# A change to a kernel

A Trainium2 kernel in raw Bass. Each change is traced through the code before it is run; then its result is given, and at the end why.

## The inputs

From the reference program:

~~~python
D_MODEL = 2048
BATCH = 1
SEQ = 256
DEPTH = 2
GRID_W = 64
HEAD_DIM = 128
A_HEADS = 8
A_KV_HEADS = 2
B_HEADS = 4
B_Q_LORA = 512
B_KV_LORA = 256
B_NOPE = 128
B_ROPE = 64
B_V = 128
C_HEADS = 4
WIN_ROWS = 8
WIN_COLS = 16
D_MIX = A_HEADS * HEAD_DIM + B_HEADS * B_V + C_HEADS * HEAD_DIM
Q_BLOCK = 128
ROPE_THETA = 10000.0
NORM_EPS = 1e-6
IN_SPLITS = (
    A_HEADS * HEAD_DIM,
    A_KV_HEADS * HEAD_DIM,
    A_KV_HEADS * HEAD_DIM,
    A_HEADS * HEAD_DIM,
    B_Q_LORA,
    B_KV_LORA,
    B_ROPE,
    B_HEADS * B_V,
    C_HEADS * HEAD_DIM,
    C_HEADS * HEAD_DIM,
    C_HEADS * HEAD_DIM,
    C_HEADS * HEAD_DIM,
)
D_IN = sum(IN_SPLITS)
DEPTH_2 = 1
MIX_WIDTH = D_MODEL
NSA_HEAD_DIM = 64
NSA_HEADS = (MIX_WIDTH // 2) // NSA_HEAD_DIM
NSA_KV_HEADS = max(1, NSA_HEADS // 4)
NSA_GROUP = NSA_HEADS // NSA_KV_HEADS
NSA_WIDTH = NSA_HEADS * NSA_HEAD_DIM
NSA_KV_WIDTH = NSA_KV_HEADS * NSA_HEAD_DIM
CMP_LEN = 32
CMP_STRIDE = 16
CMP_HIDDEN = 128
EPS = 1e-6
def setup_inputs(seed=0):
    out = dict(first_inputs(seed))
    for name, value in second_inputs(seed + 1).items():
        if name != "x":
            out[name + "_2"] = value
    return out
def setup_inputs(seed=0):
    import zlib
    import numpy as np
    out = dict(_drawn_inputs(seed))
    spreads = {}
    factors = {'b_q_norm': 2.673,
     'b_ada_2': 7.85,
     'g_norm_mix_2': 8.0,
     'g_norm_ffn_2': 26.553,
     'g_norm_final_2': 8.058,
     'cmp_pe_k_2': 8.0,
     'cmp_pe_v_2': 43.693,
     'cmp_k_w1_2': 3.299,
     'cmp_k_w2_2': 3.147,
     'g_nsa_out_2': 64.0,
     'g_ret_out_2': 8.0,
     'peer_u_2': 2.669}
    for name, (base, spread) in spreads.items():
        noise = np.random.default_rng([zlib.crc32(name.encode()), seed]).standard_normal(out[name].shape)
        drawn = base * np.exp(spread * noise) if base else spread * noise
        out[name] = __import__('jax').numpy.asarray(drawn.astype(out[name].dtype))
    for name, factor in factors.items():
        out[name] = (out[name] * factor).astype(out[name].dtype)
    return out
~~~

## The kernel

This version passes the check below. Parts that the changes do not touch are left out, as marked.

~~~python
from contextlib import ExitStack
import numpy as np
import concourse.bass as bass
from concourse import mybir
P = 128
F32 = mybir.dt.float32
F32R = mybir.dt.float32r
F16 = mybir.dt.float16
U32 = mybir.dt.uint32
ALU = mybir.AluOpType
ACT = mybir.ActivationFunctionType
AX = mybir.AxisListType.X
SEQ, DM = 256, 2048
T = SEQ // P
KD = DM // P
LAYERS = 2
HD = 128
# ... lines 18 to 20 left out
NSA_HEADS, NSA_D = 16, 64
CMP_LEN, CMP_STRIDE = 32, 16
NCMP = (SEQ - CMP_LEN) // CMP_STRIDE + 1
RET_HEADS = 8
PEER_HEADS, KEYS, TOPK = 8, 128, 16
PAIRS = PEER_HEADS * TOPK
MODS = 6
R = 4
UNIT = 2048
TM_G, FM_G, LAT_G, WO_G = 6, 6, 1, 4
LAYER_G = TM_G + FM_G + LAT_G + WO_G
# ... lines 32 to 39 left out
PART = KEYS // PARTS
PART_G = PART // R
EXPERT_ORDER = ("U0", "U1", "V0", "U2", "V1", "U3", "V2", "V3")
G_OF = {name: G_EXP + i * PART_G for i, name in enumerate(EXPERT_ORDER)}
# ... lines 44 to 47 left out
BATCH = 8
# ... lines 49 to 62 left out
A_Q, A_K, A_V, B_CQ, C_V, B_CKV, B_KR, TM_W = 0, 1024, 1280, 1536, 2048, 2560, 2816, 3072
# ... lines 64 to 66 left out
T_BANKS = (4, 5, 6, 7, 2, 3, 4, 5)
TM2_BANKS = (4, 5, 6, 2, 4, 5, 6, 2)
WQ_BANKS = (4, 5, 6, 7, 0, 1, 2, 3)
EARLY = (8, 13)
TM_END = B_KR + 64 - (TM_G - 1) * 512
GATE_CHUNKS = 16
C_Q, C_K, FM_C = 16, 20, 24
# ... lines 74 to 119 left out
        self.eng, self.sem, self.base, self.n = eng, sem, 0, 0
# ... lines 121 to 130 left out
ACTS = WL + 2 * UNIT
# ... lines 132 to 134 left out
def block(nc, stream, ada, cond, small, const1, const2, decays, keys, nbr_bias, g_post, g_final, x, out):
    ctx = ExitStack()
    def sb(name, shape, dt=F32):
        return ctx.enter_context(nc.sbuf_tensor(name, shape, dt))
    def sem(name):
        return ctx.enter_context(nc.semaphore(name))
    with ctx:
        X = sb("X", [P, T, DM])
# ... lines 143 to 147 left out
        gsc = sb("gsc", [P, 2, KD])
# ... lines 149 to 169 left out
        ps = ctx.enter_context(nc.psum_tensor("ps", [P, 8, 512], F32))
        def area(at, *dims, buf=BIG):
            n = int(np.prod(dims))
            v = buf[:, at:at + n]
            if len(dims) == 1:
                return v
            names = "abcd"[:len(dims)]
            spec = "p (" + " ".join(names) + ") -> p " + " ".join(names)
            return v.rearrange(spec, **dict(zip(names, dims)))
# ... lines 179 to 181 left out
        ident, one, power = small_of("ident"), small_of("one"), small_of("pow")
        g_pre = small_of("g_pre", 4, KD)
        g_cq, g_ckv = small_of("b_qn", 2, 4), small_of("b_kvn", 2, 2)
        Xn = area(ACTS, T, DM)
# ... lines 186 to 188 left out
        PT = area(ACTS, T, TM_W)
        PF = area(ACTS + 6144, FM_C, SEQ)
        OT = PF[:, 0:KD, :]
        ROT, C1 = ACTS + 12288, ACTS + 14848
# ... lines 193 to 198 stand in the diff
        qn_heads, qp_heads = [q.rearrange("p t (h q) -> p t h q", h=2) for q in (qnT, qpT)]
        knT, kpT = area(WL + 2048, 4, SEQ), area(WL + 3072, SEQ)
        prob = [area(HH + 1024 * i, 2, T, SEQ) for i in range(2)]
# ... lines 202 to 259 left out
        ss2, rstd2 = stat[:, 0:2], stat[:, 2:4]
# ... lines 261 to 278 left out
        unit_done = sem("unit_done")
# ... lines 280 to 282 left out
        x_load = [sem(f"x_load{j}") for j in range(3)]
# ... lines 284 to 286 left out
        x_done, xb_done, xg_done, grow_done = sem("x_done"), sem("xb_done"), sem("xg_done"), sem("grow_done")
        gg_done, xg_sum = sem("gg_done"), sem("xg_sum")
        ysq_done, ylast_sq, yg_done = sem("ysq_done"), sem("ylast_sq"), sem("yg_done")
        tm_free, fm_free = sem("tm_free"), sem("fm_free")
        half_done, shaped, act_passed = sem("half_done"), sem("shaped"), sem("act_passed")
        sq_done, prs_done, xn_done = sem("sq_done"), sem("prs_done"), sem("xn_done")
        ht_full, ht_act, ht_dve = sem("ht_full"), sem("ht_act"), sem("ht_dve")
        mod_sum, mod_done = sem("mod_sum"), sem("mod_done")
        dve_step, pool_step = sem("dve_step"), sem("pool_step")
# ... lines 296 to 298 left out
        qpt_full, qpt_done = sem("qpt_full"), sem("qpt_done")
        s_full, nb_done, exp_done, p_ready = sem("s_full"), sem("nb_done"), sem("exp_done"), sem("p_ready")
# ... lines 301 to 306 stand in the diff
        gsc_done, kz_done, cin_done = sem("gsc_done"), sem("kz_done"), sem("cin_done")
        hid_done, kc_full, kc_done = sem("hid_done"), sem("kc_full"), sem("kc_done")
# ... lines 309 to 334 left out
        TM_N = TM_G + WO_G
# ... lines 336 to 339 left out
        N_U = N_WQ + WQ_G * R
# ... lines 341 to 343 left out
        def _(sp):
            sp.dma_start(ring[:, 0, :], stream[0]).then_inc(w_ready[0], 16)
            sp.dma_start(SM[:, :], small).then_inc(small_ready, 16)
            sp.dma_start(X[:, 0, :], x[0, 0:P, :]).then_inc(x_load[0], 16)
            for half in range(2):
                cols = slice(half * (DM // 2), (half + 1) * (DM // 2))
                sp.dma_start(X[:, 1, cols], x[0, P:2 * P, cols]).then_inc(x_load[1 + half], 16)
# ... lines 351 to 359 left out
            for g in (G_CMP + 1, G_CMP + 2):
                for s in range(R):
                    if s < 2:
                        sp.wait_ge(lo_done, g * R + (s + 1 - R))
                    else:
                        sp.wait_ge(unit_done, g * R + (s + 1 - R))
# ... lines 366 to 376 left out
            sp.wait_ge(unit_done, G_OF["V3"] * R)
            sp.dma_start(gfin, g_final).then_inc(gfin_ready, 16)
            for j in range(4):
# ... lines 380 to 382 left out
                sp.dma_start(out[0, t * P:(t + 1) * P, cols], X[:, t, cols]).then_inc(out_done, 16)
            sp.wait_ge(out_done, 16 * 4)
        @blk.tensor
        def _(pe):
            mm = pe.matmul
            def unit(g, s):
                pe.wait_ge(w_ready[s], 16 * (g + 1))
            def settle():
                pe.sem_inc(pe_passed, 1)
            def keep_awake(n, bank):
                for _ in range(n):
                    mm(ps[:, bank, 0:P], ident, ident, start=True, stop=True)
# ... lines 395 to 410 left out
            def rows_group(g, n, pair, cols=512, use=None, layer=None, after_first=None, place=(0, 1, 2, 3), begun=0, rest=(), between=None):
                if not begun:
                    pe.wait_ge(tm_free, n + 1)
                for s in range(R):
                    if s == 1:
                        for norm, part in rest:
                            transposed(norm, part)
                    if between is not None and s:
                        between(s)
                    if s or not begun:
                        if use is not None:
                            operand_part(use, s)
                        if layer is not None:
                            norm_part(layer, s)
                        split(g, s)
                    rows_slice(g, s, pair, cols, place, 0 if s else begun, 24).then_inc(unit_done, 1)
                    if after_first is not None and s == 0:
                        after_first()
            def up(g, c, n, use=None, halves=None, free=1):
                pe.wait_ge(fm_free, n + free)
# ... lines 431 to 445 left out
                for k in range(KD):
# ... lines 447 to 449 left out
                    last = mm(ps[:, 4 + c, 0:SEQ], wl[:, c % 2, k * P:(k + 1) * P], hh[:, k, :], start=False,
                              stop=(k == KD - 1), skip_group_check=True)
                last.then_inc(unit_done, 1)
            def prenorm(i, banks):
                for b in range(8):
                    if b % 2 == 0:
                        pe.wait_ge(xn_done, i * 8 + (b + 2))
                    for kk in range(2):
                        k = 2 * b + kk
                        for t in range(T):
# ... lines 460 to 481 stand in the diff
                        up(l * LAYER_G + i + TM_G, c, l * FM_C + i * R + c)
                pe.wait_ge(qk_ready, 2 * (l + 1))
                for b in range(5):
                    if b == 4:
                        pe.wait_ge(fm_free, (l + 1) * FM_C + R)
                    for half in range(2):
                        for t in range(T):
                            at = (2 * b + half) * HD
                            last = pe.transpose(ps[:, b, half * SEQ + t * P:half * SEQ + (t + 1) * P],
                                                PT[:, t, at:at + HD], ident)
# ... lines 492 to 500 left out
                def scores(j):
                    i, pair = j // 2, 2 * (j % 2)
# ... lines 503 to 527 left out
                last.then_inc(unit_done, 1)
# ... lines 529 to 533 left out
                last.then_inc(unit_done, 1)
# ... lines 535 to 545 left out
                last.then_inc(unit_done, 1)
# ... lines 547 to 554 left out
                last.then_inc(unit_done, 1)
# ... lines 556 to 565 left out
                for j in range(ROUNDS):
                    i, pair, buf = j // 2, 2 * (j % 2), j % 2
# ... lines 568 to 574 left out
                    if j == ROUNDS - 2:
                        pe.wait_ge(tm_free, l * TM_N + (TM_G + 1))
# ... lines 577 to 584 left out
                            pe.wait_ge(qpt_done, l + 1)
                            settle()
                        scores(j + 2)
# ... lines 588 to 593 stand in the diff
                    for hh2 in range(2):
                        h = pair + hh2
                        for kt in range(T):
                            v = (PT[:, kt, A_V + i * HD:A_V + (i + 1) * HD] if i < 2 else
                                 vB[:, kt, h * HD:(h + 1) * HD] if i == 2 else
                                 PT[:, kt, C_V + h * HD:C_V + (h + 1) * HD])
                            last = mm(ps[:, 6 + buf, hh2 * SEQ:(hh2 + 1) * SEQ], v, probT[buf][:, hh2, kt, :],
                                      start=(kt == 0), stop=(kt == 1))
# ... lines 602 to 608 stand in the diff
                for k in range(4 * part, 4 * part + 4):
                    for t in range(T):
                        last = mm(ps[:, 3 + 4 * t, 0:NGATE], hT[:, k, t * P:(t + 1) * P],
                                  c2("w_gate", KD, NGATE)[:, k, :], start=(k == 0), stop=(k == KD - 1))
                if part == 3:
# ... lines 614 to 623 stand in the diff
                if i == 1:
                    pe.wait_ge(gw_done, 1)
                rows_group(G_TM2 + i, N_TM2 + i, i % 2, use=None if i else LAYERS, between=None if i else between_first)
            def compress(w):
                pe.wait_ge(cin_done, w + 1)
                for u in range(2):
                    unit(G_CMP + w, 2 + u)
                    for j in range(16):
                        last = mm(ps[:, w, 0:4 * NCMP], ring[:, 2 + u, j * P:(j + 1) * P],
                                  cmp_in[w][:, :, 16 * u + j, :], start=(u == 0 and j == 0), stop=(u == 1 and j == 15))
                    last.then_inc(unit_done, 1)
            def compressed_keys():
                pe.wait_ge(hid_done, 1)
                mm(ps[:, 2, 0:4 * NCMP], c2("w2k"), hid[:, 0:4 * NCMP], start=True, stop=True).then_inc(kc_full, 1)
# ... lines 638 to 711 left out
            pe.wait_ge(fm_free, N_WQ + R - 1)
            for i in range(8):
# ... lines 714 to 734 left out
                else:
                    pe.wait_ge(fm_free, N_WQ + R)
# ... lines 737 to 752 left out
            def nsa_rows(c):
                for t in range(T):
                    src = onsa[:, t * NSA_HEADS + 2 * c:t * NSA_HEADS + 2 * c + 2, :].rearrange("p a b -> p (a b)")
# ... lines 756 to 855 left out
            def down_last(g):
                split(g, R - 1)
                b = (R - 1) % 2
                for n, (t, d) in enumerate(BANK_ORDER):
# ... lines 860 to 863 left out
                    last.then_inc(y_ready if n < 7 else unit_done, 1)
# ... lines 865 to 881 left out
            def down_half_last(g, c, p):
                split(g, c)
                for t in range(T):
# ... lines 885 to 891 left out
                    last.then_inc(unit_done if t else half_ready, 1)
            def down_half_unit(g, c, p, first, free=None):
                split(g, c)
                for i2 in range(2):
                    for t in range(T):
                        if t and not i2 and free is not None:
                            pe.wait_ge(fm_free, free)
# ... lines 899 to 904 left out
                last.then_inc(unit_done, 1)
            def down_halves(q):
                pe.wait_ge(g_used, (q + 1) * PART)
                for p in range(2):
# ... lines 909 to 911 left out
                    def slots(i, first=False, end=False):
                        for c in range(R):
# ... lines 914 to 917 left out
                            if begins and c == 1:
                                pe.wait_ge(fm_free, N_U + PARTS * PART + R)
# ... lines 920 to 936 left out
            pe.wait_ge(fm_free, N_WQ + WQ_G * R - 1 + R)
            pe.wait_ge(keys_ready, 16)
            key_scores(0, 0, 12)
            pe.wait_ge(fm_free, N_U + R)
# ... lines 941 to 962 left out
        def _(act):
            def f(o, i, func, **kw):
                return nc.scalar.activation(o, i, func, **kw)
            def square_sums():
                act.wait_ge(x_load[0], 16)
                f(Xn[:, 0, :], X[:, 0, :], ACT.Square, accum_out=ss2[:, 0:1]).then_inc(sq_done, 1)
                for half in range(2):
                    act.wait_ge(x_load[1 + half], 16)
                    cols = slice(half * (DM // 2), (half + 1) * (DM // 2))
                    f(Xn[:, 1, cols], X[:, 1, cols], ACT.Square, accum_out=xs[:, half:half + 1]).then_inc(sq_done, 1)
            def prenorm(i, use, scale, shift, banks, weights=None):
                for part in range(4):
# ... lines 975 to 985 left out
                    f(hh[:, 4 * part:4 * part + 4, :], hT[:, 4 * part:4 * part + 4, :], ACT.Copy).then_inc(hh_done, 1)
            def quarters(src):
                return [src[:, 4 * part:4 * part + 4, :] for part in range(4)]
            def high_operand(parts):
                for part in range(4):
                    f(hh[:, 4 * part:4 * part + 4, :], parts[part], ACT.Copy).then_inc(hh_done, 1)
            def high(g, c, free=False, cols=512, after=None):
                act.wait_ge(w_ready[c], 16 * (g + 1))
                if not free:
                    act.wait_ge(unit_done, g * R + (c - 1) if after is None else after)
                return f(blocks(wh[:, c % 2, :], cols), blocks(ring[:, c, :], cols), ACT.Copy)
            def next_high_halves(g, c):
                g, c = g + (c + 1) // R, (c + 1) % R
                act.wait_ge(unit_done, g * R + (c - 1))
                for half, signal in ((0, hi_half), (1, hi_done)):
                    cols = slice(half * (UNIT // 2), (half + 1) * (UNIT // 2))
                    if half == 0:
                        act.wait_ge(w_ready[c], 16 * (g + 1))
# ... lines 1004 to 1009 stand in the diff
                rows_out(dst, g, col, pair, cols)
            def rows_out(dst, g, col, pair, cols=512):
                act.wait_ge(unit_done, g * R + R)
                f(dst[:, :, bass.ds(col, cols)], ps[:, 2 * pair:2 * pair + 2, 0:cols], ACT.Copy).then_inc(tm_free, 1)
# ... lines 1014 to 1021 stand in the diff
            square_sums()
            for l in range(LAYERS):
                if l:
                    next_high(l * LAYER_G, 0, True)
                for b in range(8):
                    if b == 2 and l == 0:
                        next_high(l * LAYER_G, 0, True)
                    if b == 6:
                        next_high(l * LAYER_G, 1)
                    act.wait_ge(ht_full, l * 8 + (b + 1))
                    for k in (2 * b, 2 * b + 1):
                        ins = f(hh[:, k, :], ps[:, T_BANKS[b], (k % 2) * SEQ:(k % 2 + 1) * SEQ], ACT.Copy, scale=gcol[:, k:k + 1])
                    ins.then_inc(nh_done, 1)
                if l == 0:
                    act.wait_ge(cond_ready, 16)
# ... lines 1037 to 1054 stand in the diff
                    act.wait_ge(tr_full, 8 * l + (b + 1))
                    f(qkT[:, 2 * b:2 * b + 2, :], ps[:, b, :], ACT.Copy).then_inc(tr_done, 1)
                def exps(j):
                    i, buf = j // 2, j % 2
                    act.wait_ge(nb_done, ROUNDS * l + (j + 1))
                    scale = {0: HD ** -0.5, 1: HD ** -0.5, 2: (HD + 64) ** -0.5, 3: 1.0}[i]
                    for h in range(2):
                        for t in range(T):
                            o = prob[buf][:, h, t, :]
                            src = o if i == 3 else ps[:, 2 * buf + h, t * SEQ:(t + 1) * SEQ]
                            last = f(o, src, ACT.Exp, scale=scale, bias=nb[:, buf, 2 * h + t:2 * h + t + 1],
                                     accum_out=rs[:, buf, 2 * h + t:2 * h + t + 1])
                    last.then_inc(exp_done, 1)
                def transposed_out(j):
                    act.wait_ge(t_full, ROUNDS * l + (j + 1))
                    f(probT[j % 2], ps[:, 4:6, :], ACT.Copy).then_inc(pt_done, 1)
# ... lines 1071 to 1073 left out
                act.wait_ge(unit_done, gl * R + 1)
                f(qnT, ps[:, 4:6, :], ACT.Copy).then_inc(lat_done, 1)
                act.wait_ge(unit_done, gl * R + 3)
                f(knT, ps[:, 4:6, :], ACT.Copy).then_inc(lat_done, 1)
                act.wait_ge(unit_done, gl * R + 4)
                f(vB, ps[:, 6:8, :], ACT.Copy).then_inc(lat_done, 1)
                act.sem_inc(hi_done, R)
                gw0 = l * LAYER_G + (TM_G + FM_G + LAT_G)
                def high_heads(part):
                    at = 4 * PLACE[part]
                    f(hh[:, at:at + 4, :], OT[:, 4 * part:4 * part + 4, :], ACT.Copy).then_inc(hh_done, 1)
                for j in range(ROUNDS):
                    if j == 2:
                        high(gw0, 0).then_inc(hi_done, 1)
                    if j < ROUNDS - 2:
# ... lines 1089 to 1092 left out
                        if j == 2:
                            act.wait_ge(o_done, ROUNDS * l + 2)
                            act.sem_inc(act_passed, 1)
# ... lines 1096 to 1100 left out
                act.sem_inc(act_passed, 1)
                high_heads(1)
                act.wait_ge(t_full, ROUNDS * (l + 1))
                f(probT[1], ps[:, 4:6, :], ACT.Copy).then_inc(pt_done, 1)
# ... lines 1105 to 1108 left out
                for i in range(WO_G):
                    g = l * LAYER_G + (TM_G + FM_G + LAT_G + i)
                    for c in range(R):
                        if i or c:
                            next_high(g, c)
                        if i and c == 0:
                            act.wait_ge(tm_free, l * TM_N + (TM_G + i + 2))
# ... lines 1116 to 1128 left out
                act.wait_ge(unit_done, g * R + R)
                for t in range(T):
                    if t:
                        act.wait_ge(yg_done, 5 * l + 4)
                    f(lsquares[:, t, 0:512], ps[:, 2 + t, :], ACT.Square,
                      accum_out=ypart[:, t, WO_G - 1:WO_G]).then_inc(tm_free if t else ylast_sq, 1)
# ... lines 1135 to 1156 left out
            def chunk_high(chunk):
                g, c = fm2_unit(chunk)
                late = chunk - CMP_CHUNK
                high(g, c, after=(g - 1) * R + (c + 1) if 2 <= late < 6 else None).then_inc(hi_done, 3 if late in (1, 3) else 1)
            for j in range(FM2_C):
# ... lines 1162 to 1165 left out
                if j == CMP_CHUNK + 2:
                    act.wait_ge(unit_done, G_CMP * R + R)
                    f(hid[:, 0:4 * NCMP], ps[:, 0, 0:4 * NCMP], ACT.Gelu_apprx_tanh).then_inc(hid_done, 1)
                elif j == CMP_CHUNK + 4:
                    act.wait_ge(unit_done, (G_CMP + 1) * R + R)
# ... lines 1171 to 1212 left out
            def nsa_chunks(first):
                for c in range(first, first + 4):
                    act.wait_ge(ot_full, c // 2 + 1)
                    f(OT2[0][:, c, :], ps[:, 2 + (c // 2) % 2, (c % 2) * SEQ:(c % 2 + 1) * SEQ], ACT.Copy,
                      scale=c2("g_nsa")[:, c:c + 1]).then_inc(ot_done, 1)
# ... lines 1218 to 1263 left out
            def high_v(g, c, q):
                high(g, c)
                chunk = (g - G_OF[f"V{q}"]) * R + c
# ... lines 1267 to 1289 left out
            def up_quarter(q):
                g0, dst = G_OF[f"U{q}"], act_e[q % 2]
# ... lines 1292 to 1296 left out
                g, chunk, n0 = g0 + PART_G - 1, PART - R, N_U + q * PART
# ... lines 1298 to 1395 left out
        def _(pool):
# ... lines 1397 to 1423 left out
            for j in range(3):
                pool.wait_ge(x_load[j], 16)
# ... lines 1426 to 1438 left out
            for l in range(LAYERS):
# ... lines 1440 to 1446 left out
                pool.wait_ge(unit_done, l * (LAYER_G * R) + (TM_G + FM_G) * R)
                pool.sem_inc(pool_passed, 1)
# ... lines 1449 to 1452 left out
                pl.tensor_tensor(nb8, nb8, c1("nbr")[:, None, :].to_broadcast([P, 8, SEQ]), ALU.add).then_inc(bias_masked, 1)
                modulation(l_att + ADA_ATT // 2, 2)
                pool.wait_ge(o_done, ROUNDS * (l + 1))
                pool.sem_inc(pool_passed, 1)
# ... lines 1457 to 1467 left out
                pool.wait_ge(tm_free, l * TM_N + (TM_N + 2))
                pool.sem_inc(pool_passed, 1)
# ... lines 1470 to 1473 left out
                pool.sem_inc(pool_passed, 1)
                steps(pl.tensor_scalar(xsum3, xgpart[:, :, 3], 2.0 / DM, 0.0, ALU.mult, ALU.add))
                pool.wait_ge(gg_done, 8 * l + 8)
                pool.sem_inc(pool_passed, 1)
# ... lines 1478 to 1491 left out
                pl.tensor_tensor(rstd2, ms2, power[:, 0:T], ALU.pow).then_inc(prs_done, 1)
            pool.wait_ge(x_done, T * (LAYERS + 1))
# ... lines 1494 to 1497 left out
            pool.wait_ge(unit_done, G_FM2 * R + 1)
# ... lines 1499 to 1504 left out
            pool.wait_ge(unit_done, G_WO2 * R)
# ... lines 1506 to 1518 left out
            pool.sem_inc(pool_passed, 1)
# ... lines 1520 to 1533 left out
            for p in range(4):
                cols = slice(p * 512, (p + 1) * 512)
                pool.wait_ge(y_weighted, p + 1)
                pl.tensor_tensor(X[:, 0, cols], X[:, 0, cols], ysum[1][:, 0, cols], ALU.add).then_inc(x_first, 1)
            for t in range(T):
                col = slice(t, t + 1)
# ... lines 1540 to 1547 left out
                pool.sem_inc(pool_passed, 1)
                steps(pl.tensor_scalar(ms2[:, col], ypart[:, t, 3:4], 1.0 / DM, ss2[:, col], ALU.mult, ALU.add))
                steps.done()
                pl.tensor_tensor(rstd2[:, col], ms2[:, col], power[:, 0:1], ALU.pow).then_inc(frs_done, 1)
        @blk.vector
        def _(dve):
# ... lines 1554 to 1556 left out
            def normed(block):
                cols = slice(block * 512, (block + 1) * 512)
                for t in range(T):
                    ts(Xn[:, t, cols], X[:, t, cols], rstd2[:, t:t + 1], None, ALU.mult).then_inc(xn_done, 1)
            def x_block(l, block):
# ... lines 1562 to 1573 stand in the diff
                if weights is None:
                    for block in range(4):
                        normed(block)
                else:
                    for block in range(2):
                        next_block(LAYERS - 1, block)
                def shifted(part):
                    b = 2 * part
                    dve.wait_ge(ht_full, 8 * i + (b + 1))
                    for kk in range(2):
                        k = 2 * b + kk
                        o, src = hT[:, k, :], ps[:, banks[b], kk * SEQ:(kk + 1) * SEQ]
                        ts(o, src, scale(k), shift(k), ALU.mult, ALU.add).then_inc(ht_dve, 1)
# ... lines 1587 to 1600 left out
                dve.sem_inc(dve_passed, 1)
            def quarters(src):
                return [src[:, 4 * part:4 * part + 4, :] for part in range(4)]
            def low_part(src, use, part, at=None):
# ... lines 1605 to 1607 left out
                tt(hl[:, k, :], src, hh[:, k, :].bitcast(F32), ALU.subtract).then_inc(hl_done, 1)
            def low_operand(parts, use):
# ... lines 1610 to 1612 left out
                dve.sem_inc(dve_passed, 1)
# ... lines 1614 to 1616 left out
                          ALU.subtract)
            def next_low(g, c, cols=512):
                low(g + (c + 1) // R, (c + 1) % R, cols).then_inc(lo_done, 1)
# ... lines 1620 to 1625 stand in the diff
                w = aring[:, h, :]
                stt(w, w, 1.0, crow[:, h, :], ALU.mult, ALU.mult,
                    accum_out=mod_parts[:, bass.ds(first * 2 + j, 1)]).then_inc(a_used, 1)
            def take_modulation(part):
                first, end = MOD_CUTS[part], MOD_CUTS[part + 1]
                cols = slice(first, end)
                pair = mod_parts[:, 2 * first:2 * end].rearrange("p (a b) -> p a b", b=2)
                dve.wait_ge(a_used, 2 * end + 2)
                tt(mod[:, cols], pair[:, :, 0], pair[:, :, 1], ALU.add).then_inc(mod_sum, 1)
                dve.wait_ge(mod_sum, part + 1)
                tt(mod[:, cols], mod[:, cols], small_of("b_ada")[:, cols], ALU.add).then_inc(mod_done, 1)
            def swapped(src, tmp, sin, heads, half):
# ... lines 1638 to 1640 left out
                for s in range(2):
                    st(tt(split(tmp)[:, :, :, s, :], split(src)[:, :, :, 1 - s, :],
                          s5[:, None, :, s, :].to_broadcast([P, heads, 2, half]), ALU.mult))
                st.done()
            def rotate(dst, src, tmp, cos, sin, heads, half):
                swapped(src, tmp, sin, heads, half)
                st(tt(dst, src, cos[:, None, :].to_broadcast([P, heads, cos.shape[-1]]), ALU.mult))
                st.done()
                return tt(dst, dst, tmp, ALU.add)
            low(0, 0).then_inc(lo_done, 1)
            dve.wait_ge(small_ready, 16)
            for j in range(3):
                dve.wait_ge(x_load[j], 16)
# ... lines 1654 to 1660 stand in the diff
                st(v.tensor_copy(glat[:, 4:6], g_ckv[:, l, :]))
                st.done()
            def scales(a, j):
# ... lines 1664 to 1691 stand in the diff
                dve.sem_inc(dve_passed, 1)
                dve.wait_ge(c_ready, 1)
                dve.wait_ge(c1_ready, 16)
                l_ada = l * (ADA_LAYER // 2)
                for j in range((TM_G - 2) * R):
                    if j > 1:
# ... lines 1698 to 1703 stand in the diff
                def head_squares(t):
                    sq = (rot1, rot2)[t]
                    qk = PT[:, t, 0:QK_HEADS * HD].rearrange("p (h d) -> p h d", d=HD)
                    st(tt(sq, qk, qk, ALU.mult))
                    cq = PT[:, t, B_CQ:B_CQ + 512]
                    st(stt(junk[t], cq, 1.0, cq, ALU.mult, ALU.mult, accum_out=ssq[:, 20 + t:21 + t]))
                    st.done()
                def sums_of(t):
                    sq = (rot1, rot2)[t]
                    ckv = PT[:, t, B_CKV:B_CKV + 256]
# ... lines 1714 to 1730 left out
                def gains():
                    st(tt(rot1[:, 0:8], rot1[:, 0:8], g_qk[:, l, 0, :].unsqueeze(1).to_broadcast([P, 8, HD]), ALU.mult))
                    st(tt(rot1[:, 8:10], rot1[:, 8:10], g_qk[:, l, 1, :].unsqueeze(1).to_broadcast([P, 2, HD]), ALU.mult))
# ... lines 1734 to 1736 left out
                def turn(t):
                    st(tt(heads_of(t), rot1, c1("cos", T, HD)[:, t, None, :].to_broadcast([P, QK_HEADS, HD]), ALU.mult))
                    st.done()
                    tt(heads_of(t), heads_of(t), rot2, ALU.add).then_inc(qk_ready, 1)
                    dve.wait_ge(qk_ready, l * 2 + (t + 1))
                for j in range(FM_G * R):
# ... lines 1743 to 1749 stand in the diff
                    elif j == 2:
                        sums_of(0)
                    elif j == 3:
                        head_squares(1)
                    elif j == 4:
                        sums_of(1)
                        dve.sem_inc(qss_done, 1)
# ... lines 1757 to 1770 left out
                        latents()
                    elif j == 10:
# ... lines 1773 to 1779 stand in the diff
                for k in range(6):
                    dve.wait_ge(tr_full, 8 * l + (6 + k // 2))
# ... lines 1782 to 1784 left out
                def maxima(j):
                    i, buf = j // 2, j % 2
                    dve.wait_ge(s_full, ROUNDS * l + (j + 1))
                    pair = ps[:, 2 * buf:2 * buf + 2, :]
                    src = pair.rearrange("p h (t k) -> p (h t) k", t=T)
                    scale = {0: HD ** -0.5, 1: HD ** -0.5, 2: (HD + 64) ** -0.5, 3: 1.0}[i]
                    if i == 3:
# ... lines 1792 to 1796 left out
                        src = prob[buf].rearrange("p h t k -> p (h t) k")
                    st(v.tensor_reduce(mx[:, buf, 0:4], src, AX, ALU.max))
                    st.done()
                    ts(nb[:, buf, 0:4], mx[:, buf, 0:4], -scale, None, ALU.mult).then_inc(nb_done, 1)
                def low_heads(part):
                    low_part(OT[:, 4 * part:4 * part + 4, :], l, part, PLACE[part])
                def normalise(j):
# ... lines 1804 to 1808 left out
                    tt(p4, p4, rinv[:, buf, 0:4].unsqueeze(2).to_broadcast([P, 4, SEQ]), ALU.mult).then_inc(p_ready, 1)
# ... lines 1810 to 1815 left out
                dve.wait_ge(unit_done, gl * R + 2)
# ... lines 1817 to 1829 left out
                dve.wait_ge(unit_done, gl * R + R)
                dve.sem_inc(lo_done, R)
                dve.wait_ge(shaped, (l + 1) * GATE_CHUNKS)
                g0 = l * LAYER_G + (TM_G + FM_G + LAT_G)
                for j in range(ROUNDS):
# ... lines 1835 to 1850 left out
                    tt(OT[:, heads, :].rearrange("p h k -> p (h k)"), ps[:, 6 + j % 2, :],
                       PF[:, heads, :].rearrange("p h k -> p (h k)"), ALU.mult).then_inc(o_done, 1)
# ... lines 1853 to 1857 left out
                dve.sem_inc(dve_passed, 1)
# ... lines 1859 to 1864 left out
                for j in range(WO_G * R):
# ... lines 1866 to 1876 left out
                    if i and c == 1:
# ... lines 1878 to 1881 left out
                        tt(Y[:, :, w], Y[:, :, w], gpost[:, w].unsqueeze(1).to_broadcast([P, T, 512]), ALU.mult).then_inc(yg_done, 1)
# ... lines 1883 to 1887 left out
                dve.wait_ge(unit_done, (g0 + WO_G) * R)
# ... lines 1889 to 1895 left out
                dve.sem_inc(dve_passed, 1)
# ... lines 1897 to 1919 left out
            def blocks_of(w, half, gp):
                chunk, rows = (KC, VC)[w], slice(half * 64, half * 64 + 64)
                for a in range(2):
                    src = PF2[rows, chunk + gp, :].rearrange("p (n b) -> p b n", b=16)[:, :, a:a + NCMP]
# ... lines 1924 to 1990 left out
            def padded_keys(br):
                if br == 0:
                    dve.wait_ge(zeroed, 4)
                chunk = (KS, KW)[br]
# ... lines 1995 to 2058 left out
            def normed_retention(i):
                dve.wait_ge(rrs_done, i + 1)
                for t in range(T):
                    src = ps[:, 4 + 2 * i:6 + 2 * i, :].rearrange("p b (r t e) -> p t b r e", r=2, t=T)[:, t]
# ... lines 2063 to 2137 left out
            def low_v(g, c, q):
                low(g, c)
                chunk = (g - G_OF[f"V{q}"]) * R + c
# ... lines 2141 to 2150 left out
            summed = [0]
# ... lines 2152 to 2180 left out
            for t in range(T):
# ... lines 2182 to 2201 left out
                for s in range(2):
                    for part in range(2):
                        picks, heads = slice(part * PAIRS // 2, (part + 1) * PAIRS // 2), slice(part * 4, part * 4 + 4)
                        shape = [P, PAIRS // 2, TOPK]
# ... lines 2206 to 2263 left out
            def gate_sum(n, bank, b):
                dve.wait_ge(g_full, n + 1)
                src = ps[:, bank:bank + 2, :].rearrange("p k c -> p (k c)").rearrange("p (t s i) -> p i t s", t=BATCH, s=4)
# ... lines 2267 to 2280 left out
            def gate_slots(q, g, i, begins=False, pieces=None):
                dst = act_e[(q + 1) % 2]
# ... lines 2283 to 2360 left out
            def up_quarter(q):
# ... lines 2362 to 2377 left out
                dst, chunk = act_e[q % 2], PART - R
# ... lines 2379 to 2466 left out
def col(vec):
# ... lines 2468 to 2598 left out
~~~

## The check

Each version is built for the chip and then run in the instruction-level simulator with its race detector on. The run must end, and the outputs must be finite and agree with the reference within bounds. A version can fail by a data race, a semaphore race, a deadlock, NaN or inf, wrong values, a read of memory that it has not written, or a refusal by the build. The simulator fills memory that was never written with NaN and refuses most reads of bytes that still belong to an earlier tile.

## Change 1, to the kernel above

~~~diff
--- before.py
+++ after.py
@@ -193,6 +193,7 @@
         rot1, rot2 = area(ROT, QK_HEADS, HD), area(ROT + 1280, QK_HEADS, HD)
         junk = [area(ROT + 1280, 512), area(ROT, 512)]
         krot = area(0, 2, T, 64)
+        rrow = area(256 + DM, SEQ)
         qkT = area(WH, QK_HEADS, SEQ)
         cqT, ckvT = area(WH + 2560, 4, SEQ), area(WH + 3584, 2, SEQ)
         qnT, qpT, vB = PT[:, :, 512:1024], PT[:, :, B_CQ:B_CQ + 512], PT[:, :, 0:512]
@@ -301,6 +302,7 @@
         t_full, pt_done, pv_full, o_done = sem("t_full"), sem("pt_done"), sem("pv_full"), sem("o_done")
         s_masked = sem("s_masked")
         yrs_done = sem("yrs_done")
+        rrow_full, rrow_done, fm_scaled = sem("rrow_full"), sem("rrow_done"), sem("fm_scaled")
         pe_passed, pool_passed, dve_passed = sem("pe_passed"), sem("pool_passed"), sem("dve_passed")
         decay_ready = [sem("decay_ready0"), sem("decay_ready1")]
         c2_ready, zeroed, gates_full, gw_done = sem("c2_ready"), sem("zeroed"), sem("gates_full"), sem("gw_done")
@@ -460,22 +462,32 @@
                             last = pe.transpose(ps[:, banks[b], kk * SEQ + t * P:kk * SEQ + (t + 1) * P],
                                                 Xn[:, t, k * P:(k + 1) * P], ident)
                     last.then_inc(ht_full, 1)
-            def transposed(i, part, banks=T_BANKS):
+            def transposed(i, part, banks=T_BANKS, src=X):
                 pe.wait_ge(xn_done, i * 8 + 2 * (part + 1))
                 for b in (2 * part, 2 * part + 1):
                     for kk in range(2):
                         k = 2 * b + kk
                         for t in range(T):
                             last = pe.transpose(ps[:, banks[b], kk * SEQ + t * P:kk * SEQ + (t + 1) * P],
-                                                Xn[:, t, k * P:(k + 1) * P], ident)
+                                                src[:, t, k * P:(k + 1) * P], ident)
                     last.then_inc(ht_full, 1)
+            def root_row(l):
+                pe.wait_ge(prs_done, l + 1)
+                for t in range(T):
+                    last = mm(ps[:, 7, t * P:(t + 1) * P], rstd2[:, t:t + 1].to_broadcast([P, P]), ident, start=True, stop=True)
+                last.then_inc(rrow_full, 1)
             pe.wait_ge(small_ready, 16)
+            for j in range(3):
+                pe.wait_ge(x_load[j], 16)
             with pe.Fori(0, LAYERS) as l:
-                for part in range(3):
+                for part in range(2):
                     transposed(l, part)
                 for i in range(TM_G - 2):
-                    rows_group(l * LAYER_G + i, l * TM_N + i, i % 2, layer=None if i else l, rest=() if i else ((l, 3),))
+                    rows_group(l * LAYER_G + i, l * TM_N + i, i % 2, layer=None if i else l, rest=() if i else ((l, 2), (l, 3)))
+                root_row(l)
                 for p, cols in ((0, 512), (1, TM_END)):
+                    if p:
+                        pe.wait_ge(rrow_done, l + 1)
                     rows_group(l * LAYER_G + (TM_G - 2 + p), l * TM_N + (TM_G - 2 + p), p, cols)
                 with pe.Fori(0, FM_G) as i:
                     for c in range(R):
@@ -588,6 +600,7 @@
                     pe.wait_ge(pt_done, ROUNDS * l + (j + 1))
                     if j == 0:
                         pe.wait_ge(lat_done, 3 * l + 3)
+                        pe.wait_ge(fm_scaled, (l + 1) * FM_C)
                         settle()
                     if j >= 2:
                         pe.wait_ge(o_done, ROUNDS * l + (j - 1))
@@ -602,7 +615,8 @@
                     last.then_inc(pv_full, 1)
                 for i in range(WO_G):
                     rows_group(gw + i, l * TM_N + (TM_G + i), i % 2, use=None if i else l, place=PLACE, begun=0 if i else EARLY[1])
-                keep_awake(40, 7)
+                keep_awake(20, 7)
+            keep_awake(20, 7)
             def gates(part):
                 pe.wait_ge(hh_done, LAYERS * 4 + (part + 1))
                 settle()
@@ -614,10 +628,10 @@
                     last.then_inc(gates_full, 1)
             def between_first(s):
                 if s < 3:
-                    transposed(LAYERS, s + 1, TM2_BANKS)
+                    transposed(LAYERS, s + 1, TM2_BANKS, Xn)
                 gates(s)
-            transposed(LAYERS, 0, TM2_BANKS)
-            transposed(LAYERS, 1, TM2_BANKS)
+            transposed(LAYERS, 0, TM2_BANKS, Xn)
+            transposed(LAYERS, 1, TM2_BANKS, Xn)
             pe.wait_ge(c2_ready, 16)
             gates(0)
             for i in range(TM2_G):
@@ -1004,6 +1018,15 @@
                     f(wh[:, c % 2, cols], ring[:, c, cols], ACT.Copy).then_inc(signal, 1)
             def next_high(g, c, free=False, cols=512):
                 high(g + (c + 1) // R, (c + 1) % R, free, cols).then_inc(hi_done, 1)
+            def rooted_slots(g, col, pair, cols=512, after=512):
+                for c in range(R):
+                    next_high(g, c, False, cols if c < R - 1 else after)
+                rooted_out(g, col, pair, cols)
+            def rooted_out(g, col, pair, cols=512):
+                act.wait_ge(unit_done, g * R + R)
+                for t in range(T):
+                    last = f(PT[:, t, col:col + cols], ps[:, 2 * pair + t, 0:cols], ACT.Copy, scale=rstd2[:, t:t + 1])
+                last.then_inc(tm_free, 1)
             def rows_slots(dst, g, col, pair, free=False, cols=512, after=512):
                 for c in range(R):
                     next_high(g, c, free and c == 0, cols if c < R - 1 else after)
@@ -1014,8 +1037,11 @@
             def half_out(dst, g, c, chunk):
                 act.wait_ge(unit_done, g * R + (c + 1))
                 f(dst[:, chunk, :], ps[:, 4 + c, SEQ:2 * SEQ], ACT.Copy).then_inc(half_done, 1)
-            def shape(dst, n, chunk, func):
-                act.wait_ge(fm_free, n + (R + 1))
+            def shape(dst, n, chunk, func, summed=None):
+                if summed is None:
+                    act.wait_ge(fm_free, n + (R + 1))
+                else:
+                    act.wait_ge(summed, n + 1)
                 act.sem_inc(act_passed, 1)
                 f(dst[:, chunk, :], dst[:, chunk, :], func).then_inc(shaped, 1)
             high(0, 0, True).then_inc(hi_done, 1)
@@ -1037,18 +1063,19 @@
                     f(crow, crow, ACT.Silu).then_inc(c_ready, 1)
                 for c in range(2, R):
                     next_high(l * LAYER_G, c)
-                rows_out(PT, l * LAYER_G, 0, 0)
+                act.wait_ge(prs_done, l + 1)
+                rooted_out(l * LAYER_G, 0, 0)
                 for i in range(1, TM_G - 2):
-                    rows_slots(PT, l * LAYER_G + i, i * 512, i % 2)
+                    rooted_slots(l * LAYER_G + i, i * 512, i % 2)
                 g = l * LAYER_G + (TM_G - 2)
-                rows_slots(PT, g, (TM_G - 2) * 512, 0, after=TM_END)
-                rows_slots(PT, g + 1, (TM_G - 1) * 512, 1, cols=TM_END)
+                rooted_slots(g, (TM_G - 2) * 512, 0, after=TM_END)
+                rooted_slots(g + 1, (TM_G - 1) * 512, 1, cols=TM_END)
                 for j in range(FM_C - 1):
                     next_high(l * LAYER_G + (TM_G + j // R), j % R)
                     if j:
                         half_out(PF, l * LAYER_G + (TM_G + (j - 1) // R), (j - 1) % R, j - 1)
                     if 2 <= j < GATE_CHUNKS + 2:
-                        shape(PF, l * FM_C + (j - 2), j - 2, ACT.Silu)
+                        shape(PF, l * FM_C + (j - 2), j - 2, ACT.Silu, fm_scaled)
                 for j in (FM_C - 2, FM_C - 1):
                     half_out(PF, l * LAYER_G + (TM_G + j // R), j % R, j)
                 for b in range(0, 5, 2):
@@ -1562,12 +1589,12 @@
                 w = slice(block * 512, (block + 1) * 512)
                 for t in range(T):
                     stt(X[:, t, w], Y[:, t, w], yr[:, t:t + 1], X[:, t, w], ALU.mult, ALU.add).then_inc(
-                        x_done if block == 3 else xb_done, 1)
+                        xn_done if l + 1 < LAYERS else x_done if block == 3 else xb_done, 1)
             def next_block(l, block):
                 if block == 3:
                     dve.wait_ge(x_done, T * (l + 2))
                 else:
-                    dve.wait_ge(xb_done, 6 * l + 2 * (block + 1))
+                    dve.wait_ge(xb_done, 2 * (block + 1))
                 normed(block)
             def prenorm(i, use, scale, shift, banks, weights=None):
                 dve.wait_ge(prs_done, i + 1)
@@ -1620,6 +1647,10 @@
             def column_sum(dst, n, c, chunk):
                 dve.wait_ge(half_done, n + 1)
                 tt(dst[:, chunk, :], dst[:, chunk, :], ps[:, 4 + c, 0:SEQ], ALU.add).then_inc(fm_free, 1)
+            def rooted_sum(n, c, chunk):
+                column_sum(PF, n, c, chunk)
+                dve.wait_ge(fm_free, R + n + 1)
+                tt(PF[:, chunk, :], PF[:, chunk, :], rrow, ALU.mult).then_inc(fm_scaled, 1)
             def modulation(first, j):
                 h = j % 2
                 dve.wait_ge(a_ready[h], first * 16 + 16 * (j // 2 + 1))
@@ -1654,7 +1685,7 @@
             dve.sem_inc(tm_free, 2)
             dve.sem_inc(fm_free, 4)
             dve.sem_inc(a_used, 2)
-            dve.sem_inc(x_done, 2)
+            dve.sem_inc(x_done, 2 * LAYERS)
             def take_gains(l):
                 st(v.tensor_copy(gcol, g_pre[:, l, :]))
                 st(v.tensor_copy(glat[:, 0:4], g_cq[:, l, :]))
@@ -1664,28 +1695,18 @@
                 stt(gsc[:, a, :], mod[:, j * KD:(j + 1) * KD], 1.0, g_pre[:, LAYERS + a, :], ALU.add, ALU.mult).then_inc(gsc_done, 1)
                 dve.wait_ge(gsc_done, a + 1)
             take_gains(0)
+            dve.sem_inc(xn_done, 8)
             for l in range(LAYERS):
-                dve.wait_ge(prs_done, l + 1)
-                for block in range(3):
-                    if l:
-                        if block == 2:
-                            x_block(l - 1, block)
-                        next_block(l - 1, block)
-                    else:
-                        normed(block)
                 for b in range(8):
                     dve.wait_ge(nh_done, l * 8 + (b + 1))
                     for k in (2 * b, 2 * b + 1):
                         ins = stt(hl[:, k, :], ps[:, T_BANKS[b], (k % 2) * SEQ:(k % 2 + 1) * SEQ], gcol[:, k:k + 1],
                                   hh[:, k, :].bitcast(F32), ALU.mult, ALU.subtract)
                     ins.then_inc(nl_done, 1)
+                    if l and b in (1, 3):
+                        x_block(l - 1, 2 + b // 2)
                     if b == 3:
                         next_low(l * LAYER_G, 0)
-                        if l:
-                            x_block(l - 1, 3)
-                            next_block(l - 1, 3)
-                        else:
-                            normed(3)
                     elif b == 5:
                         next_low(l * LAYER_G, 1)
                 dve.wait_ge(nl_done, l * 8 + 8)
@@ -1698,6 +1719,9 @@
                         next_low(l * LAYER_G + j // R, j % R)
                     modulation(l_ada, j)
                 for j in range(2 * R):
+                    if j == 1:
+                        dve.wait_ge(rrow_full, l + 1)
+                        v.tensor_copy(rrow, ps[:, 7, 0:SEQ]).then_inc(rrow_done, 1)
                     next_low(l * LAYER_G + (TM_G - 2 + j // R), j % R, TM_END if R - 1 <= j < 2 * R - 1 else 512)
                     if j < R + 2:
                         modulation(l_ada + (TM_G // 2 - 1) * R, j)
@@ -1743,7 +1767,9 @@
                     if j < FM_G * R - 1:
                         next_low(l * LAYER_G + (TM_G + j // R), j % R)
                     if j:
-                        column_sum(PF, l * FM_C + (j - 1), (j - 1) % R, j - 1)
+                        if j == 1:
+                            dve.wait_ge(rrow_done, l + 1)
+                        rooted_sum(l * FM_C + (j - 1), (j - 1) % R, j - 1)
                     if j == 1:
                         dve.wait_ge(tm_free, l * TM_N + (TM_G + 2))
                         head_squares(0)
@@ -1773,7 +1799,7 @@
                         turn(1)
                     for a in FM_MODS[j]:
                         modulation(l_ada + ADA_TM // 2, a)
-                column_sum(PF, l * FM_C + (FM_C - 1), R - 1, FM_C - 1)
+                rooted_sum(l * FM_C + (FM_C - 1), R - 1, FM_C - 1)
                 for b in (1, 3):
                     dve.wait_ge(tr_full, 8 * l + (b + 1))
                     v.tensor_copy(qkT[:, 2 * b:2 * b + 2, :], ps[:, b, :].rearrange("p (a b) -> p a b", a=2)).then_inc(tr_done, 1)
~~~

### Trace

1. Hunks, in order.
- `rrow = area(256 + DM, SEQ)`: BIG columns 2304 to 2560.
- New semaphores `rrow_full`, `rrow_done`, `fm_scaled`.
- `transposed` reads `src`, default X, instead of Xn. `root_row` writes bank 7. PE waits on `x_load`. Parts 2 and 3 move into slot 1 of group 0.
- PE waits on `rrow_done` before the last TM group, and on `fm_scaled` at round 0.
- `keep_awake(40, 7)` is cut to 20 per layer, plus 20 after the loop. The later `transposed` calls pass Xn.
- ACT: `rooted_out` scales PT rows by `rstd2`; `shape` may wait on `fm_scaled`; a `prs_done` wait is added.
- DVE: `x_block` increments `xn_done` unless the layer is last; the `xb_done` threshold drops `6 * l`; `rooted_sum` is added; `x_done` starts at 4 and `xn_done` at 8; the `normed` and `next_block` calls and the `prs_done` wait leave the layer loop; `rrow` is copied from bank 7.

2. Arithmetic. The row scale commutes with the gain and the projection. TM outputs have tokens on partitions, so `scale=rstd2[:, t:t + 1]` is the right `[P, 1]` operand. FM outputs have tokens along the free axis. The matmul computes lhsT.T @ rhs, as the Trainium skill's TensorE page states: lhsT[k, m] = rstd[k] and rhs = ident give out[m, n] = rstd[n]. Every partition of bank 7 holds the 256 row scales, t at columns 128t. All 24 FM chunks go through `rooted_sum`, 23 in the loop and one after it; all six TM groups go through `rooted_out`. None is missed or scaled twice.

3. `xn_done`. `transposed(i, part)` waits for 8i + 2(part + 1). For l=0 the thresholds are 2, 4, 6, 8, and `dve.sem_inc(xn_done, 8)` comes after DVE's `x_load` waits. For l=1 they are 10 to 16; `x_block(0, 0..3)` adds 2 each in block order. Blocks 0 and 1 lie in left-out lines, as they did before; blocks 2 and 3 are issued at b = 1 and 3, from `2 + b // 2`. For i=2, `normed` adds 8 again, to 24. Block 0 is k 0 to 3, exactly part 0. The counts agree.

4. `x_done` and `xb_done`. The last layer's blocks 0 to 2 raise `xb_done` to 2, 4, 6, matching `2 * (block + 1)`. Its block 3 raises `x_done` from 4 to 6; both `T * (l + 2)` with l=1 and Pool's `T * (LAYERS + 1)` are 6. Would a middle wait for 4 now pass early? No printed line has one; left-out Pool lines could, and that stays unseen.

5. Can moving part 2 deadlock group 0? At l=1 PE does parts 0 and 1 (xn 10, 12), then slot 0, then at s=1 parts 2 and 3.
- ACT handles b 0 to 3 from the first two parts. DVE handles b=0 and 1, issues block 2 (xn 14), handles b=2 and 3, issues block 3 (xn 16), then `next_low` for slot 1.
- Slot 0 needs only k 0 to 3. ACT's b=4 needs part 2, which needs nothing from ACT past b=1 beyond slot 0's operands.
- ACT's `next_high(l * LAYER_G, 1)` at b=6 waits for one unit of the group; slot 0 precedes the late transposes, so it is met. DVE's slot-2 low at b=5 is of the same kind.
- At l=0 all `xn_done` waits are met at once.
No cycle is found.

6. Banks of the late transposes. Part 2 uses banks 2 and 3, part 3 banks 4 and 5. Banks 4 and 5 held b=0 and 1, whose consumers slot 0 needed; in addition part 3 at l=1 waits for block 3, issued after the `nl` of b=3. At l=1 banks 2 and 3 last held the final WO group, read by ACT's `lsquares`. Part 2 waits for xn 14, which follows `nh_done` for b=1, which ACT issues after those reads; the Trainium skill's PSUM page gives ACT and DVE as strict FIFO. Group 1, pair 1, overwrites banks 2 and 3 only after all norm parts have been consumed. Ordered.

7. Bank 7. Its part-1 data (b=3) is consumed before slot 1 can run. `root_row` comes after four complete groups; later TM groups use banks 0 to 3. DVE waits on `rrow_full`, copies and signals; FM's c=3 writes bank 7 only after `pe.wait_ge(rrow_done, l + 1)`. Is there a cycle? DVE at j=0 prepares group 4 slot 1, which asks for at most the units of group 3; `root_row` follows those directly. At j=1 the copy runs, and PE is then in group 4 or waiting before group 5. No cycle.

8. `rstd2`. Pool writes it before `prs_done`. PE waits inside `root_row`; ACT waits before the first `rooted_out`. Pool's next write at the layer end follows `pool.wait_ge(tm_free, l * TM_N + (TM_N + 2))`, which counts ACT's TM reads, and a `unit_done` wait past the PE read. DVE formerly waited for `prs_done` before the layer, so Pool cannot have needed later DVE work to produce it; moving the wait to ACT after its operands adds no cycle.

9. PT and Xn alias at ACTS. ACT's squares write Xn at l=0; `prs_done`, which Pool derives from those sums, precedes the PT writes. At l=1 PE's reads of old PT end before WO's `unit_done`, which ACT has waited for. DVE scratch writes precede its `nl` increments. PE no longer reads Xn inside the loop, so PT has no new reader to wait for.

10. `fm_scaled`. `column_sum` for n raises `fm_free` to R + n + 1; `rooted_sum` waits for exactly that, then multiplies. ACT's `shape` waits for n + 1, and DVE's trip j-1 supplies chunk j-2 without needing a later ACT action. PE waits for 24(l + 1) before PV at round 0; rounds 6 and 7, which use chunks 16 to 23, get scores only later. `rrow` at l=1 is rewritten by the same DVE after those reads, with PE's `fm_scaled` wait in the chain to `rrow_full`.

11. Space for `rrow`. BIG is already allocated, so nothing grows. DVE writes it before its first read. Which buffers share columns 2304 to 2560 is in left-out layout lines; `krot`, live during FM, occupies 0 to 256 and ends below it. This cannot be closed in print.

12. The removed DVE wait. X is now updated in blocks 2 and 3 without `prs_done`. Could Pool still be reading old X? Printed Pool lines there use `xgpart`, `gg_done` and small statistics; the reader of X for the cross sums is left out. The printed reads by PE at layer 0 and by DVE itself are ordered. PE's new reads at l=1 wait per block on `xn_done`; the l=1 updates of X come after all projections.

13. Legality. The broadcast stationary operand is fp32 like `ident`, 128 by 128, writing PSUM. DVE copies PSUM to SBUF; ACT takes a `[P, 1]` fp32 scale. X is fp32, as Xn was. Two runs of 20 `keep_awake` matmuls still end the last layer, and bank 7 has no pending reader after the PV results were consumed.

14. Forecast: a pass. The riskiest new access is PE transposing X while DVE updates it in place; the `xn_done` increment on each `stt` of a block closes it. Remaining doubt lies with unseen neighbours of `rrow`, and with unseen users of `x_done` or of old X.

Verdict before the run: it passes the check (chance of passing: 73 in 100).

### Result

The version passed the check. It also gave the right result on a Trainium2 chip.

## Why change 1 passed

A near version failed with a data race:

~~~text
RaceCondition: Single-core race (core 0)
READ(gsc) without proper synchronization with prior op WRITE(gsc) which is DVE instruction #2, but this READ is only synchronized with DVE instructions through #0.
Prior Instruction I-11652 : DVE TensorCopy out=[dt.float32@gsc_set:[[32, 128], [1, 16]]] in=[dt.float32@SM_set+161:[[461, 128], [1, 16]]]  update:S[dve_step]++1
Current Instruction I-8065 : ACT Activation wait:S[ht_full]>=1 out=[dt.float32r@hhl_set:[[8192, 128], [1, 256]]] in=[dt.float32@ps_set+2048:[[4096, 128], [1, 256]], 0, dt.float32@gsc_set:[[32, 128], [1, 1]], 0] func=ActivationFunctionType.Copy 
~~~

From that version to this one:

~~~diff
--- before.py
+++ after.py
@@ -463,5 +463,5 @@
                                                 Xn[:, t, k * P:(k + 1) * P], ident)
                     last.then_inc(ht_full, 1)
-            def transposed(i, part, banks=T_BANKS):
+            def transposed(i, part, banks=T_BANKS, src=X):
                 pe.wait_ge(xn_done, i * 8 + 2 * (part + 1))
                 for b in (2 * part, 2 * part + 1):
@@ -470,5 +470,5 @@
                         for t in range(T):
                             last = pe.transpose(ps[:, banks[b], kk * SEQ + t * P:kk * SEQ + (t + 1) * P],
-                                                X[:, t, k * P:(k + 1) * P], ident)
+                                                src[:, t, k * P:(k + 1) * P], ident)
                     last.then_inc(ht_full, 1)
             def root_row(l):
@@ -629,8 +629,8 @@
             def between_first(s):
                 if s < 3:
-                    transposed(LAYERS, s + 1, TM2_BANKS)
+                    transposed(LAYERS, s + 1, TM2_BANKS, Xn)
                 gates(s)
-            transposed(LAYERS, 0, TM2_BANKS)
-            transposed(LAYERS, 1, TM2_BANKS)
+            transposed(LAYERS, 0, TM2_BANKS, Xn)
+            transposed(LAYERS, 1, TM2_BANKS, Xn)
             pe.wait_ge(c2_ready, 16)
             gates(0)
@@ -1687,5 +1687,4 @@
             dve.sem_inc(a_used, 2)
             dve.sem_inc(x_done, 2 * LAYERS)
-            dve.sem_inc(xn_done, 8)
             def take_gains(l):
                 st(v.tensor_copy(gcol, g_pre[:, l, :]))
@@ -1697,4 +1696,5 @@
                 dve.wait_ge(gsc_done, a + 1)
             take_gains(0)
+            dve.sem_inc(xn_done, 8)
             for l in range(LAYERS):
                 for b in range(8):
~~~

The place that nearly broke is layer 0's first use of `gcol`. ACT scales the transposed X by `scale=gcol[:, k:k + 1]` after waiting only on `ht_full`. The old chain ran through DVE: `take_gains(0)`, then `normed`, then `xn_done`, PE's transposes and `ht_full`. The change removes `normed` from the loop, so the only DVE event left in that chain at layer 0 is `dve.sem_inc(xn_done, 8)`.

Here it stands after `take_gains(0)`, which waits for its copies with `st.done()`. ACT's wait on `ht_full` therefore implies that the gains have been written.

In the near version the increment stood before `take_gains`. PE could transpose at once, and the simulator refused ACT's read of `gsc` (evidently the storage under `gcol`): "WRITE(gsc) ... DVE instruction #2, but this READ is only synchronized with DVE instructions through #0". The message names the pair: a DVE TensorCopy from SM and an ACT Activation that waits `ht_full>=1`.

The deciding rule is in the skill pages and the message: engines are ordered only through semaphores, so the release must follow the write. Passing `Xn` to the later transposes belongs to the near diff too, but the message does not concern it.

The trace in hindsight. The forecast was right, but the deciding edge was missed. Step 3 placed `dve.sem_inc(xn_done, 8)` only "after DVE's `x_load` waits"; it did not note that the increment also follows `take_gains(0)`, which protects `gcol`. Step 14 named the in-place X update as the riskiest access; its `xn_done` order does hold, but it leaves out the gains.

Step 1 is wrong that parts 2 and 3 move into slot 1 of group 0: only part 2 moves, since the old `rest` already held `(l, 3)`; step 5 has it right. Steps 4, 11 and 12 left doubts on left-out lines: middle waits on `x_done`, the neighbours of `rrow`, Pool's reads of old X. The simulator pass settles them for the checker, and the chip run gave the right result. Steps 6 and 8 also lean on left-out Pool and ACT code.

To carry over. When a removed producer step carried a semaphore chain between engines, list every other write that the chain also published, such as gains copied earlier on that engine, and check that the substitute increment follows their completion.
